# A change to a kernel

A Trainium2 kernel in Tile. Each change is traced through the code before it is run; then its result is given, and at the end why.

## The inputs

From the reference program:

~~~python
D_MODEL = 1024
BATCH = 1
SEQ = 1024
DEPTH = 1
MEM_LEN = 256
N_MIXERS = 4
GROUP_WIDTH = D_MODEL // N_MIXERS
DIL_HEADS = 4
DIL_HEAD_DIM = GROUP_WIDTH // DIL_HEADS
DIL_BRANCHES = ((128, 1), (512, 4), (2048, 16))
ATTN_BLOCK = 128
RET_HEADS = 4
RET_DK = GROUP_WIDTH // RET_HEADS
RET_DV = GROUP_WIDTH // RET_HEADS
RET_CHUNK = 128
GLA_HEADS = 4
GLA_DV = GROUP_WIDTH // GLA_HEADS
GLA_DK = GLA_DV // 2
GLA_GATE_RANK = 16
GLA_TAU = 16.0
GLA_CHUNK = 64
S5_CH = 16
S5_GROUPS = GROUP_WIDTH // S5_CH
S5_STATE = 64
S5_DT_MIN = 1e-3
S5_DT_MAX = 1e-1
MEM_HEADS = 4
MEM_HEAD_DIM = D_MODEL // MEM_HEADS
D_FF = (8 * D_MODEL + 767) // 768 * 256
DEEPNORM_ALPHA = (2 * DEPTH) ** 0.25
DEEPNORM_BETA = (8 * DEPTH) ** -0.25
LN_EPS = 1e-5
NEG_INF = -1e30
D_IN = sum(IN_SIZES)
kernel_name = 'hybrid_dilated_ret_gla_s5_block'
_first_inputs = setup_inputs
_narrow_inputs = setup_inputs
~~~

The reference program's inputs, by name, type and shape:

~~~text
x: float32 [1, 1024, 1024]
mem: float32 [1, 256, 1024]
w_in: float32 [1, 1024, 2832]
ret_gn_g: float32 [1, 256]
gla_w_gate: float32 [1, 16, 128]
gla_b_gate: float32 [1, 128]
gla_gn_g: float32 [1, 256]
s5_a_re: float32 [1, 16, 64]
s5_a_im: float32 [1, 16, 64]
s5_log_dt: float32 [1, 16]
s5_b_re: float32 [1, 16, 64, 16]
s5_b_im: float32 [1, 16, 64, 16]
s5_c_re: float32 [1, 16, 16, 64]
s5_c_im: float32 [1, 16, 16, 64]
s5_d: float32 [1, 16, 16]
s5_w_glu: float32 [1, 256, 256]
s5_b_glu: float32 [1, 256]
w_mix_out: float32 [1, 1024, 1024]
ln_mix_g: float32 [1, 1024]
ln_mix_b: float32 [1, 1024]
w_mem_q: float32 [1, 1024, 1024]
w_mem_kv: float32 [1, 1024, 2048]
w_mem_o: float32 [1, 1024, 1024]
ln_mem_g: float32 [1, 1024]
ln_mem_b: float32 [1, 1024]
w_ff_gate: float32 [1, 1024, 2816]
w_ff_up: float32 [1, 1024, 2816]
w_ff_down: float32 [1, 2816, 1024]
ln_ff_g: float32 [1, 1024]
ln_ff_b: float32 [1, 1024]
~~~

## The kernel

This version passes the check below. Parts that the changes do not touch are left out, as marked.

~~~python
import math
from contextlib import ExitStack
import numpy as np
import concourse.bass as bass
import concourse.tile as tile
from concourse import mybir
F32 = mybir.dt.float32
F32R = mybir.dt.float32r
I32 = mybir.dt.int32
U8 = mybir.dt.uint8
AF = mybir.ActivationFunctionType
ALU = mybir.AluOpType
PSUM = bass.MemoryType.PSUM
P = 128
S = 1024
NT = S // P
D = 1024
KC = D // P
DFF = 2816
NFF = DFF // P
# ... lines 21 to 60 stand in the diff
        mm(out, l[0], r[1], start=False, stop=False)
        mm(out, l[1], r[0], start=False, stop=stop)
# ... lines 63 to 71 stand in the diff
        t = self.small(s + "t", [P, n])
        nc.vector.tensor_scalar(out=y.bitcast(I32), in0=v.bitcast(I32), scalar1=1, scalar2=None,
                                op0=ALU.logical_shift_right)
        nc.vector.tensor_scalar(out=y.bitcast(I32), in0=y.bitcast(I32), scalar1=-1.0, scalar2=1597463007.0,
                                op0=ALU.mult, op1=ALU.add)
        for _ in range(3):
            nc.vector.tensor_tensor(out=t, in0=y, in1=y, op=ALU.mult)
            nc.vector.tensor_tensor(out=t, in0=t, in1=v, op=ALU.mult)
            nc.vector.tensor_scalar(out=t, in0=t, scalar1=-0.5, scalar2=1.5, op0=ALU.mult, op1=ALU.add)
            nc.vector.tensor_tensor(out=y, in0=y, in1=t, op=ALU.mult)
# ... lines 82 to 88 stand in the diff
        st = self.small("lnst", [P, 2, 6])
        for i in range(2):
            nc.vector.bn_stats(out=st[:, i, :], in_=x[:, i * 512:(i + 1) * 512])
        mv = self.small("lnmv", [P, 2])
        nc.vector.bn_aggr(out=mv, in_=st.rearrange("p a b -> p (a b)"))
        v = self.small("lnv", [P, 1])
        nc.vector.tensor_scalar(out=v, in0=mv[:, 1:2], scalar1=EPS, scalar2=None, op0=ALU.add)
        rs = self.rsqrt(v, 1, "ln")
        nc.vector.scalar_tensor_tensor(out=x, in0=x, scalar=mv[:, 0:1], in1=g, op0=ALU.subtract, op1=ALU.mult)
        nc.vector.scalar_tensor_tensor(out=x, in0=x, scalar=rs, in1=b, op0=ALU.mult, op1=ALU.add)
    def transpose_x(self, x, dst, tt):
        nc = self.nc
        c0 = (tt % 4) * P
        for q in range(2):
            ps = self.ps.tile([P, 4, P], F32, tag="tr", name=self.nm("xt"), bufs=2)
# ... lines 104 to 106 left out
            for kp in range(2):
                o = 2 * q + kp
                src = ps[:, 2 * kp:2 * kp + 2, :]
                hi = dst[0][o].rearrange("p (k t) -> p k t", k=2)[:, :, c0:c0 + P]
                lo = dst[1][o].rearrange("p (k t) -> p k t", k=2)[:, :, c0:c0 + P]
                self.split(hi, lo, src)
    def new_xT(self, s):
        return [[self.big(s, F32R) for _ in range(4)] for _ in range(2)]
    @staticmethod
    def kT(xT, k):
        return [xT[i][k // 2][:, (k % 2) * 512:(k % 2) * 512 + 512] for i in range(2)]
    def mem_kv(self):
# ... lines 119 to 126 stand in the diff
            m[1].append(lo)
        def mem(k):
            return [m[i][k // 4][:, (k % 4) * 256:(k % 4) * 256 + 256] for i in range(2)]
        self.KT = [[self.big("KT", F32R) for _ in range(2)] for _ in range(2)]
        self.V = [[self.big("V", F32R) for _ in range(2)] for _ in range(2)]
        for f in range(8):
            w = self.loadw(self.a["w_kT"][f])
            ps = self.ps.tile([P, 256], F32, tag="ps", name=self.nm("kt"))
            for k in range(KC):
                self.mm3(ps, [x[:, k * P:(k + 1) * P] for x in w], mem(k), k == 0, k == KC - 1)
            sl = slice((f % 4) * 256, (f % 4) * 256 + 256)
            self.split(self.KT[0][f // 4][:, sl], self.KT[1][f // 4][:, sl], ps)
        for cg in range(2):
            ps = [self.ps.tile([P, 512], F32, tag="ps", name=self.nm("v")) for _ in range(2)]
            for kp in range(4):
                w = self.loadw(self.a["w_v"][cg, kp])
                for kk in range(2):
                    k = 2 * kp + kk
                    for mt in range(2):
                        self.mm3(ps[mt], [x[:, mt * P:(mt + 1) * P] for x in mem(k)],
                                 [x[:, kk * 512:(kk + 1) * 512] for x in w], k == 0, k == KC - 1)
            for mt in range(2):
                sl = slice(cg * 512, (cg + 1) * 512)
                self.split(self.V[0][mt][:, sl], self.V[1][mt][:, sl], ps[mt])
    def token_major(self, wname, lhs, tts, g, b, then=None):
        nc = self.nc
        for cgs in ((0,), (1,), (2, 3)):
            w = {cg: [self.loadw(self.a[wname][cg, i]) for i in range(2)] for cg in cgs}
            for tt in tts:
                for cg in cgs:
                    ps = self.ps.tile([P, 256], F32, tag="ps", name=self.nm("tm"))
                    for k in range(KC):
                        r = [x[:, (k % 4) * 256:(k % 4) * 256 + 256] for x in w[cg][k // 4]]
                        self.mm3(ps, lhs(k, tt), r, k == 0, k == KC - 1)
                    o = self.X[tt][:, cg * 256:(cg + 1) * 256]
                    nc.vector.scalar_tensor_tensor(out=o, in0=o, scalar=ALPHA, in1=ps, op0=ALU.mult, op1=ALU.add)
                if 3 in cgs:
                    self.layer_norm(self.X[tt], g, b)
                    if then:
                        then(tt)
    def mix(self, y):
# ... lines 168 to 174 stand in the diff
            return [x[:, (tt % 4) * P:(tt % 4 + 1) * P] for x in self.kT(y[tt // 4], k)]
        def then(tt):
            if tt == 3:
                xT[0] = self.new_xT("x1T")
                for t in range(4):
                    self.transpose_x(self.X[t], xT[0], t)
        self.token_major("w_mix", lhs, range(NT), g, b, then)
        return xT
    def mem_heads(self, xT):
        nc = self.nc
        oT = [[], []]
        for h in range(4):
# ... lines 187 to 189 left out
                ps = self.ps.tile([P, 512], F32, tag="ps", name=self.nm("q"))
# ... lines 191 to 194 left out
            for tp in range(2):
                ps = self.ps.tile([P, 2, 256], F32, tag="ps", name=self.nm("s"))
                for t in range(2):
                    c0 = (2 * tp + t) * P
# ... lines 199 to 216 left out
            pT = [self.big("pT", F32R) for _ in range(2)]
            for mt in range(2):
                ps = self.ps.tile([P, 4, P], F32, tag="tr", name=self.nm("pt"), bufs=2)
# ... lines 220 to 226 left out
                ps = self.ps.tile([P, 512], F32, tag="ps", name=self.nm("pv"))
# ... lines 228 to 235 left out
    def mem_out(self, oT, hf, g, b, then=None):
# ... lines 237 to 255 left out
    def ffn(self, xT, out):
# ... lines 257 to 259 left out
        for fs in groups:
            hT = []
            for f in fs:
                acc = {}
# ... lines 264 to 266 left out
                        ps = self.ps.tile([P, 512], F32, tag="ps", name=self.nm("gu"))
# ... lines 268 to 271 left out
                hh, hl = self.big("hTh", F32R), self.big("hTl", F32R)
                for hf in range(2):
# ... lines 274 to 276 left out
                    sl = slice(hf * 512, (hf + 1) * 512)
# ... lines 278 to 280 left out
            first, last = fs is groups[0], fs is groups[-1]
            for tt in range(NT):
                for nh in range(2):
                    ps = self.ps.tile([P, 512], F32, tag="ps", name=self.nm("dn"))
                    for i in range(len(hT)):
                        self.mm3(ps, [x[:, tt * P:(tt + 1) * P] for x in hT[i]],
                                 [x[:, nh * 512:(nh + 1) * 512] for x in wd[i]], i == 0, i == len(hT) - 1)
                    o = self.X[tt][:, nh * 512:(nh + 1) * 512]
                    if first:
# ... lines 290 to 293 left out
                if last:
                    self.layer_norm(self.X[tt], g, b)
                    nc.sync.dma_start(out[tt], self.X[tt])
# ... lines 297 to 303 stand in the diff
            sl = slice(hf * 512, (hf + 1) * 512)
            self.split(self.xh[k][:, sl], self.xl[k][:, sl], raw[:, sl])
    def xm(self, k, sl):
        return [self.xh[k][:, sl], self.xl[k][:, sl]]
    def proj_first(self, ps0):
        nc = self.nc
        self.load_x()
        acc = [[ps0.tile([P, 512], F32, tag="p0", name=self.nm("p0")) for _ in range(2)] for _ in range(4)]
        for kp in range(4):
            self.load_xk(2 * kp, nc.scalar)
            w = self.loadw(self.a["w_p0"][kp])
            self.load_xk(2 * kp + 1, nc.scalar)
            for kk in range(2):
                k = 2 * kp + kk
                for f in range(4):
# ... lines 319 to 352 stand in the diff
        w = [self.loadw(self.a[name][i][:, :min(c, KC - c * i) * n], min(c, KC - c * i) * n)
             for i in range(-(-KC // c))]
        out = [self.big(s) for _ in range(2)]
        for tt in range(NT):
            ps = self.ps.tile([P, n], F32, tag="ps", name=self.nm(s))
            for k in range(KC):
                self.mm3(ps, self.xm(k, slice(tt * P, (tt + 1) * P)),
                         [x[:, (k % c) * n:(k % c + 1) * n] for x in w[k // c]], k == 0, k == KC - 1)
            self.copy(out[tt // 4][:, (tt % 4) * 256:(tt % 4 + 1) * 256], ps[:, :256])
            if n > 256:
                self.copy(self.glow[:, tt, :], ps[:, 256:])
        return [out[tt // 4][:, (tt % 4) * 256:(tt % 4 + 1) * 256] for tt in range(NT)]
    def dilated(self, f, q, k, v):
        nc = self.nc
        Z = []
        for h in range(2):
            z = self.big("Z")
            nc.sync.dma_start(z, self.a["dil_bias"][2 * f + h])
            Z.append(z)
        pb, tb = [self.big("dp") for _ in range(2)], [self.big("dpT") for _ in range(2)]
# ... lines 373 to 387 stand in the diff
                                               scale=0.125, scalar=-3e38, op0=ALU.add, op1=ALU.max, accum_out=m)
                nc.vector.tensor_scalar(out=m, in0=m, scalar1=-1.0, scalar2=None, op0=ALU.mult)
                nc.scalar.activation(out=p[:, :n], in_=p[:, :n], func=AF.Exp, bias=m, scale=1.0,
                                     accum_out=l[:, h:h + 1])
                for b0 in range(0, i + 1, 4):
                    b1 = min(i + 1, b0 + 4)
                    t = self.ps.tile([P, 4, P], F32, tag="tr", name=self.nm("dt"), bufs=2)
# ... lines 395 to 407 stand in the diff
        return y
    def silu_gate(self, g, gn):
        nc = self.nc
        for f in range(2):
            for hf in range(2):
                x = g[f][:, hf * 512:(hf + 1) * 512]
                t = self.half("gate")
# ... lines 415 to 418 left out
    def head_norm(self, o, gate, y, tt, scale=None):
# ... lines 420 to 432 left out
        if scale is not None:
            nc.vector.tensor_tensor(out=rs, in0=rs, in1=scale[0], op=ALU.mult)
        on = self.half("hn")
        for h in range(4):
            nc.vector.tensor_scalar(out=on[:, h * 64:(h + 1) * 64], in0=o[h], scalar1=mv[:, h, 0:1],
                                    scalar2=rs[:, h:h + 1], op0=ALU.subtract, op1=ALU.mult)
        t = self.ps.tile([P, 4, P], F32, tag="tr", name=self.nm("hy"), bufs=2)
        for f in range(2):
            nc.tensor.transpose(t[:, f, :], on[:, f * P:(f + 1) * P], self.ident)
            sl = slice(tt * P, (tt + 1) * P)
            nc.vector.tensor_tensor(out=y[f][:, sl], in0=t[:, f, :], in1=gate[f][:, sl], op=ALU.mult)
# ... lines 444 to 455 stand in the diff
            t = self.ps.tile([P, 4, P], F32, tag="tr", name=self.nm("rk"), bufs=2)
            for f in range(2):
                nc.tensor.transpose(t[:, f, :], k[f][:, tt * P:(tt + 1) * P], self.ident)
            o = kdt[tt // 4][:, (tt % 4) * 256:(tt % 4 + 1) * 256]
            nc.vector.tensor_tensor(out=o.rearrange("p (h d) -> p h d", h=4),
                                    in0=t[:, :2, :].rearrange("p a (b d) -> p (a b) d", b=2),
                                    in1=kd.unsqueeze(2).to_broadcast([P, 4, 64]), op=ALU.mult)
# ... lines 463 to 470 left out
        for tt in range(NT):
            sl = slice(tt * P, (tt + 1) * P)
# ... lines 473 to 491 left out
    def gla(self, q, k, v, g):
        nc = self.nc
        gate = self.silu_gate(g, self.gn_gla)
        gT = self.big("glowT")
        for i in range(2):
            t = self.ps.tile([P, 4, P], F32, tag="tr", name=self.nm("gt"), bufs=2)
            for j in range(4):
                nc.tensor.transpose(t[:16, j, :], self.glow[:, 4 * i + j, :], self.ident)
            self.copy(gT[:16, i * 512:(i + 1) * 512], t[:16].rearrange("p a b -> p (a b)"))
        wg, bg = self.gla_w, self.gla_b
        la, b = self.big("la"), self.big("lb")
        for i in range(2):
            ps = self.ps.tile([P, 512], F32, tag="ps", name=self.nm("gz"))
            sl = slice(i * 512, (i + 1) * 512)
            nc.tensor.matmul(ps, wg, gT[:16, sl], start=True, stop=True)
            z = self.half("gz")
            nc.scalar.activation(out=z, in_=ps, func=AF.Abs, bias=bg, scale=1.0)
# ... lines 509 to 524 stand in the diff
                                           op0=ALU.mult, op1=ALU.mult)
# ... lines 526 to 530 left out
        dcy = self.small("gdcy", [P, 16], bufs=1)
        nc.scalar.activation(out=dcy, in_=b3[:, :, 63], func=AF.Exp, scale=1.0 / 16)
        nc.vector.tensor_tensor(out=la.rearrange("p (c n) -> p c n", n=64), in0=bl.to_broadcast([P, 16, 64]),
                                in1=b3, op=ALU.subtract)
        nc.scalar.activation(out=la, in_=la, func=AF.Exp, scale=1.0 / 16)
        nc.vector.tensor_tensor(out=kd, in0=la, in1=k, op=ALU.mult)
        kdt = self.big("gkdt")
        for i in range(2):
            t = self.ps.tile([P, 4, P], F32, tag="tr", name=self.nm("gk"), bufs=2)
            for j in range(4):
                c = (4 * i + j) * P
                nc.tensor.transpose(t[:, j, :], kd[:, c:c + P], self.ident)
# ... lines 543 to 549 stand in the diff
            u = (c % 2) * 512 + tt * 64
# ... lines 551 to 555 left out
            nc.vector.scalar_tensor_tensor(out=R[:, c * 64 + 64:c * 64 + 128], in0=R[:, c * 64:c * 64 + 64],
                                           scalar=dcy[:, c:c + 1], in1=U[:, u:u + 64],
# ... lines 558 to 564 stand in the diff
            for h in range(4):
                r = slice(64 * (h // 2), 64 * (h // 2) + 64)
                nc.tensor.matmul(s[:, h // 2, (h % 2) * P:(h % 2 + 1) * P], ke[r, sl], qi[h % 2][r, sl],
                                 start=True, stop=True)
            w = att[:, (tt % 2) * 512:(tt % 2) * 512 + 512]
            nc.vector.copy_predicated(out=w.rearrange("p (a n) -> p a n", a=2),
                                      mask=self.gla_mask.rearrange("p (a n) -> p a n", a=2), data=s[:, :, :256])
            o = self.ps.tile([P, 2, 512], F32, tag="pd", name=self.nm("go"), bufs=2)
            oh = [o[:, h // 2, (h % 2) * 64:(h % 2) * 64 + 64] for h in range(4)]
            for h in range(4):
                r = slice(64 * (h // 2), 64 * (h // 2) + 64)
                nc.tensor.matmul(oh[h], w[:, h * P:(h + 1) * P], v[tt][:, h * 64:(h + 1) * 64],
                                 start=True, stop=False)
                for e in range(2):
                    c = 2 * tt + e
                    nc.tensor.matmul(oh[h][64 * e:64 * e + 64], qi[h % 2][r, c * 64:c * 64 + 64],
                                     R[r, c * 64:c * 64 + 64], start=False, stop=True,
                                     tile_position=(64 * (h // 2), 64 * e))
            self.head_norm(oh, gate, y, tt)
        return y
# ... lines 585 to 591 stand in the diff
        v.tensor_scalar(out=k, in0=x, scalar1=1.4426950408889634, scalar2=M, op0=ALU.mult, op1=ALU.add)
        v.tensor_scalar(out=k, in0=k, scalar1=M, scalar2=None, op0=ALU.subtract)
        v.scalar_tensor_tensor(out=r, in0=k, scalar=-0.693359375, in1=x, op0=ALU.mult, op1=ALU.add)
        v.scalar_tensor_tensor(out=r, in0=k, scalar=2.12194440e-4, in1=r, op0=ALU.mult, op1=ALU.add)
# ... lines 596 to 609 stand in the diff
        v.tensor_tensor(out=ph, in0=ph, in1=sn, op=ALU.add)
        v.tensor_scalar(out=sn, in0=ph, scalar1=M, scalar2=M, op0=ALU.add, op1=ALU.subtract)
        v.tensor_tensor(out=ph, in0=ph, in1=sn, op=ALU.subtract)
        v.scalar_tensor_tensor(out=cs, in0=ph, scalar=-1.0, in1=ph, op0=ALU.mult, op1=ALU.max)
        self.nc.scalar.activation(out=sn, in_=ph, func=AF.Sin, scale=6.283185)
        self.nc.scalar.activation(out=cs, in_=cs, func=AF.Sin, scale=-6.283185, bias=self.halfpi)
# ... lines 616 to 622 stand in the diff
        dt = self.exp_precise(dt, 8, "xa")
# ... lines 624 to 626 left out
        v.tensor_scalar(out=k, in0=k, scalar1=M, scalar2=None, op0=ALU.subtract)
        c1 = 6.28125
        c2 = float(np.float32(np.round((2 * math.pi - c1) * 2 ** 20) / 2 ** 20))
        c3 = 2 * math.pi - c1 - c2
        for c in (c1, c2, c3):
            v.scalar_tensor_tensor(out=th, in0=k, scalar=-c, in1=th, op0=ALU.mult, op1=ALU.add)
        v.tensor_scalar(out=f, in0=th, scalar1=0.15915494309189535, scalar2=None, op0=ALU.mult)
        fh, fl = t("fh", 8), t("fl", 8)
# ... lines 635 to 643 left out
        ph, sn, cs = t("ph", 8, 9), t("sn", 8, 9), t("cs", 8, 9)
        bc = lambda x: x.unsqueeze(2).to_broadcast([P, 8, 9])
# ... lines 646 to 654 left out
        v.reciprocal(out=den, in_=den)
# ... lines 656 to 674 left out
        c0 = [t("c0r", 8, 32), t("c0i", 8, 32)]
# ... lines 676 to 681 left out
        self.s5 = dict(pr=pr, pi=pi, rp=rp, fh=fh, fl=fl, bb=bb, c=[cr, ci], c0=c0)
    def s5_powers(self, src, t0, j0, neg, s):
        nc, v = self.nc, self.nc.vector
        pr, pi = [self.s5[q][:, j0:j0 + 4, t0:t0 + 8].unsqueeze(3).to_broadcast([P, 4, 8, 16]) for q in ("pr", "pi")]
        xr, xi = [src[i][:, j0:j0 + 4, :].unsqueeze(2).to_broadcast([P, 4, 8, 16]) for i in range(2)]
        out = []
        for i in range(2):
# ... lines 689 to 691 left out
            v.tensor_tensor(out=a4, in0=pr, in1=(xr, xi)[i], op=ALU.mult)
# ... lines 693 to 699 stand in the diff
                if i == 0:
                    v.tensor_tensor(out=o, in0=a4[r], in1=b4[r], op=ALU.subtract)
                elif neg:
                    v.scalar_tensor_tensor(out=o, in0=a4[r], scalar=-1.0, in1=b4[r], op0=ALU.mult, op1=ALU.subtract)
                else:
                    v.tensor_tensor(out=o, in0=a4[r], in1=b4[r], op=ALU.add)
            out.append(w)
        return out
    def s5_half(self, h):
        nc, v = self.nc, self.nc.vector
        B = self.s5b
        j0 = 4 * h
        su = self.su[h]
        su3 = su.rearrange("p (s c) -> p s c", c=P)
        Dt = []
        for jj in range(4):
# ... lines 716 to 722 stand in the diff
            Dt.append(d3)
        W = self.s5_powers(self.s5["bb"], 0, j0, False, B["W"])
        Cp = self.s5_powers(self.s5["c"], 1, j0, True, B["C"])
        Vw = []
        for i in range(2):
            o = B["V"][i]
            for b in range(2):
                t = self.ps.tile([P, 4, P], F32, tag="tr", name=self.nm("sV"), bufs=2)
                for q in range(4):
                    c = (4 * b + q) * P
                    nc.tensor.transpose(t[:, q, :], W[i][:, c:c + P], self.ident)
                self.copy(o[:, b * 512:(b + 1) * 512], t.rearrange("p a b -> p (a b)"))
            Vw.append(o)
        kp = self.ps.tile([P, 4, 2, 32], F32, tag="ps", name=self.nm("sK"))
        for jj in range(4):
            for dd in range(2):
                for i in range(2):
                    c = (2 * jj + dd) * P
                    nc.tensor.matmul(kp[:, jj, dd, :], W[i][:, c:c + P], self.s5["c0"][i][:, j0 + jj, :],
# ... lines 742 to 745 left out
        ph, rot = B["t"], B["rot"]
        r3 = lambda q: q.rearrange("p (j c) -> p j c", c=P)
# ... lines 748 to 754 stand in the diff
                for dd in range(2):
# ... lines 756 to 758 left out
        z, zz = B["z"], ph
        zr, zi, ta, tb = r3(z[:, :512]), r3(z[:, 512:]), r3(zz[:, :512]), r3(zz[:, 512:])
        tt = lambda o, a, b, op: v.tensor_tensor(out=o, in0=a, in1=b, op=op)
        tt(zr, cs, vp[0], ALU.mult)
        tt(ta, sn, vp[1], ALU.mult)
# ... lines 764 to 779 left out
        lo, hi = slice(0, P - 1), slice(1, P)
# ... lines 781 to 786 left out
        X = [xr, xi]
        C4d = [q.rearrange("p (j t i) -> p j t i", j=4, t=8) for q in Cp]
        g2 = B["g"][h]
        for tq in range(2):
            yp = self.ps.tile([P, 4, P], F32, tag="ps", name=self.nm("sy"))
# ... lines 792 to 796 left out
            for t in range(4):
                for i in range(2):
                    for jj in range(4):
                        nc.tensor.matmul(yp[32 * jj:32 * jj + 32, t, :], C4d[i][:, jj, 4 * tq + t, :],
                                         X[i][:, jj, :], start=False, stop=i == 1 and t == 3, tile_position=(0, 32 * jj))
            sl = slice(tq * 512, (tq + 1) * 512)
            yv, u = self.half("s5y"), self.half("s5u")
            v.scalar_tensor_tensor(out=yv, in0=su[:, sl], scalar=self.s5d[:, h:h + 1],
# ... lines 805 to 809 left out
            v.scalar_tensor_tensor(out=g2[:, sl], in0=u, scalar=1.0, in1=yv, op0=ALU.add, op1=ALU.mult)
        return g2
    def s5_glu(self, g2):
        nc, v = self.nc, self.nc.vector
        y = [self.big("yd") for _ in range(2)]
        for f in range(2):
            gq = self.s5b["C"][f]
            v.tensor_scalar(out=gq, in0=g2[f], scalar1=0.25, scalar2=None, op0=ALU.mult)
            for tq in range(2):
                sl = slice(tq * 512, (tq + 1) * 512)
                ps = self.ps.tile([P, 512], F32, tag="ps", name=self.nm("glu"))
                for k in range(2):
                    nc.tensor.matmul(ps, self.wglu[:, k, f * P:(f + 1) * P], g2[k][:, sl], start=k == 0, stop=k == 1)
                th = self.half("s5t")
                nc.scalar.activation(out=th, in_=ps, func=AF.Tanh, bias=self.bglu[:, f:f + 1], scale=0.25)
                v.scalar_tensor_tensor(out=y[f].rearrange("p (c t) -> p t c", t=8)[:, 4 * tq:4 * tq + 4, :],
                                       in0=th.rearrange("p (t c) -> p t c", c=P), scalar=1.0,
                                       in1=gq[:, sl].rearrange("p (t c) -> p t c", c=P), op0=ALU.add, op1=ALU.mult)
# ... lines 828 to 865 stand in the diff
        rv = self.proj_v("w_rv", "rv", 256)
        rq = [self.proj_fm(6 + i, "rq") for i in range(2)]
        rg = [self.proj_fm(10 + i, "rg") for i in range(2)]
        yb = self.retention(rq, rk, rv, rg)
        return ya + yb + yc + yd
    def split_y(self, y):
        out = [self.new_xT("yT"), self.new_xT("yT")]
        for hf in range(2):
            for k in (0, 1, 4, 5, 6, 7, 2, 3):
                h, l = self.kT(out[hf], k)
                self.split(h, l, y[k][:, hf * 512:(hf + 1) * 512])
# ... lines 877 to 893 stand in the diff
    return np.concatenate([w[k * P:(k + 1) * P, c0:c0 + n] for k in ks], axis=1)
def tables():
# ... lines 896 to 901 left out
    f["dil_bias"] = np.stack(z)
# ... lines 903 to 905 left out
    order = [lg[h] for h in (0, 2, 1, 3)]
    hh = 2 * np.arange(2)[None, :] + np.arange(P)[:, None] // 64
# ... lines 908 to 916 left out
def host(i):
# ... lines 918 to 927 left out
    for nm, src in (("w_mix", "w_mix_out"), ("w_o", "w_mem_o")):
        w = np.asarray(i[src])[0]
        f[nm] = np.stack([np.stack([chunks_k(w, c * 256, 256, range(4 * h, 4 * h + 4)) for h in range(2)])
                          for c in range(4)])
    for nm, src in (("w_q", "w_mem_q"), ("w_gate", "w_ff_gate"), ("w_up", "w_ff_up")):
        w = np.asarray(i[src])[0]
        f[nm] = np.stack([chunks_k(w, t * P, P, range(KC)) for t in range(w.shape[1] // P)])
    f["w_down"] = np.asarray(i["w_ff_down"])[0].reshape(NFF, P, D)
    for nm in ("ln_mix", "ln_mem", "ln_ff"):
        for s in ("_g", "_b"):
            f[nm + s] = np.broadcast_to(np.asarray(i[nm + s])[0], (P, D))
    f["ident"] = np.eye(P, dtype=np.float32)
# ... lines 940 to 948 stand in the diff
    f["w_dv"] = np.stack([chunks_k(wdv, 0, 272, [min(k, KC - 1) for k in range(3 * h, 3 * h + 3)]) for h in range(3)])
    for n in ("gv", "rv"):
        f["w_" + n] = np.stack([chunks_k(w, o[n], 256, range(4 * h, 4 * h + 4)) for h in range(2)])
# ... lines 952 to 955 left out
    f["s5a"] = np.concatenate([st(are), st(aim), st(np.repeat(ldt[:, None], 64, axis=1))], axis=1)
    f["s5bc"] = np.concatenate([st(br), st(bi), st(cr.transpose(0, 2, 1)), st(ci.transpose(0, 2, 1))], axis=1)
# ... lines 958 to 974 left out
~~~

## The check

Each version is built for the chip and then run in the instruction-level simulator with its race detector on. The run must end, and the outputs must be finite and agree with the reference within bounds. A version can fail by a data race, a semaphore race, a deadlock, NaN or inf, wrong values, a read of memory that it has not written, or a refusal by the build. The simulator fills memory that was never written with NaN and refuses most reads of bytes that still belong to an earlier tile. Tile gives a tile its slot at its first write; tiles of one tag take their slots in the order in which the code first writes them, while other ready work may be reordered; a deadlock over slots is found when the kernel is built.

## Change 1, to the kernel above

~~~diff
--- before.py
+++ after.py
@@ -21,40 +21,50 @@
 ALPHA = 2.0 ** 0.25
 EPS = 1e-5
 WCH = 1024
-C4 = 35
+C4 = 38
 class Kernel:
     def __init__(self, ctx, tc, a):
         self.tc, self.nc, self.a, self.es = tc, tc.nc, a, ctx
         self.c4 = ctx.enter_context(tc.tile_pool(name="c4", bufs=C4))
-        self.wp = ctx.enter_context(tc.tile_pool(name="wp", bufs=4))
         self.cst = ctx.enter_context(tc.tile_pool(name="cst", bufs=1))
         self.sp = ctx.enter_context(tc.tile_pool(name="sp", bufs=4))
         self.n = 0
+        self.touch = None
         self.alt = 0
         self.ident = self.const("ident", [P, P])
     def nm(self, s):
         self.n += 1
         return f"{s}{self.n}"
-    def const(self, name, shape, dt=F32):
-        t = self.cst.tile(shape, dt, tag=name, name=self.nm(name))
+    def const(self, name, shape, dt=F32, pool=None):
+        t = (pool or self.cst).tile(shape, dt, tag=name, name=self.nm(name))
         self.nc.sync.dma_start(t, self.a[name])
         return t
     def big(self, s, dt=F32):
-        return self.c4.tile([P, 1024], dt, tag="c4", name=self.nm(s))
+        t = self.c4.tile([P, 1024], dt, tag="c4", name=self.nm(s))
+        i = self.nc.gpsimd.memset(t[:, 0:2], 0.0)
+        if self.touch is not None:
+            self.tc.add_manual_dep(i.ins, self.touch.ins.name, mybir.DependencyInfo(
+                mybir.DependencyClass.NoSync, mybir.DependencyReason.DATA), reason="allocation order")
+        self.touch = i
+        return t
     def half(self, s, dt=F32):
         return self.sp.tile([P, 512], dt, tag="t2", name=self.nm(s))
     def small(self, s, shape, dt=F32, bufs=4):
         return self.sp.tile(shape, dt, tag=s, name=self.nm(s), bufs=bufs)
     def split(self, hi, lo, src):
-        self.nc.scalar.copy(out=hi, in_=src)
+        self.last_split = self.nc.scalar.copy(out=hi, in_=src)
         self.nc.vector.tensor_tensor(out=lo, in0=src, in1=hi.bitcast(F32), op=ALU.subtract)
     def loadw(self, src, n=1024, eng=None):
-        raw = self.wp.tile([P, WCH], F32, tag="wraw", name=self.nm("wraw"), bufs=2)
+        raw = self.wp.tile([P, WCH], F32, tag="wraw", name=self.nm("wraw"), bufs=self.wb[0])
         (eng or self.nc.sync).dma_start(raw[:, :n], src)
-        hi = self.wp.tile([P, WCH], F32R, tag="whi", name=self.nm("whi"))
-        lo = self.wp.tile([P, WCH], F32R, tag="wlo", name=self.nm("wlo"))
+        hi = self.wp.tile([P, WCH], F32R, tag="whi", name=self.nm("whi"), bufs=self.wb[1])
+        lo = self.wp.tile([P, WCH], F32R, tag="wlo", name=self.nm("wlo"), bufs=self.wb[1])
         self.split(hi[:, :n], lo[:, :n], raw[:, :n])
         return hi[:, :n], lo[:, :n]
+    def gate(self, ins, anchor):
+        self.tc.add_manual_dep(ins.ins, anchor.ins.name, mybir.DependencyInfo(
+            mybir.DependencyClass.Sync, mybir.DependencyReason.DATA), reason="late")
+        return ins
     def mm3(self, out, l, r, start, stop):
         mm = self.nc.tensor.matmul
         mm(out, l[0], r[0], start=start, stop=False)
@@ -63,9 +73,8 @@
     def copy(self, out, in_):
         self.alt ^= 1
         if self.alt:
-            self.nc.scalar.copy(out=out, in_=in_)
-        else:
-            self.nc.vector.tensor_copy(out, in_)
+            return self.nc.scalar.copy(out=out, in_=in_)
+        return self.nc.vector.tensor_copy(out, in_)
     def rsqrt(self, v, n, s):
         nc = self.nc
         y = self.small(s + "y", [P, n])
@@ -82,7 +91,7 @@
         return y
     def bcast_row(self, name):
         t = self.big(name)
-        self.nc.sync.dma_start(t, self.a[name])
+        self.gate(self.nc.sync.dma_start(t, self.a[name]), self.last)
         return t
     def layer_norm(self, x, g, b):
         nc = self.nc
@@ -119,8 +128,8 @@
         nc = self.nc
         m = [[], []]
         for i in range(2):
-            raw = self.wp.tile([P, WCH], F32, tag="wraw", name=self.nm("wraw"), bufs=2)
-            nc.sync.dma_start(raw[:, :1024], self.a["memT"][i])
+            raw = self.wp.tile([P, WCH], F32, tag="wraw", name=self.nm("wraw"), bufs=self.wb[0])
+            self.gate(nc.sync.dma_start(raw[:, :1024], self.a["memT"][i]), self.last)
             hi, lo = self.big("memh", F32R), self.big("meml", F32R)
             self.split(hi, lo, raw[:, :1024])
             m[0].append(hi)
@@ -168,7 +177,7 @@
         nc = self.nc
         self.X = [self.big("X") for _ in range(NT)]
         for tt in range(NT):
-            nc.sync.dma_start(self.X[tt], self.a["x"][tt])
+            self.gate(nc.sync.dma_start(self.X[tt], self.a["x"][tt]), self.last)
         g, b = self.bcast_row("ln_mix_g"), self.bcast_row("ln_mix_b")
         xT = [None, None]
         def lhs(k, tt):
@@ -297,7 +306,7 @@
     def load_x(self):
         self.xh, self.xl = [None] * KC, [None] * KC
     def load_xk(self, k, eng):
-        raw = self.wp.tile([P, WCH], F32, tag="wraw", name=self.nm("xraw"), bufs=2)
+        raw = self.wp.tile([P, WCH], F32, tag="wraw", name=self.nm("xraw"), bufs=self.wb[0])
         eng.dma_start(raw[:, :1024], self.a["xT"][k])
         self.xh[k], self.xl[k] = self.big("xh", F32R), self.big("xl", F32R)
         for hf in range(2):
@@ -319,34 +328,60 @@
                     for hf in range(2):
                         self.mm3(acc[f][hf], [x[:, kk * 512 + f * P:kk * 512 + (f + 1) * P] for x in w],
                                  self.xm(k, slice(hf * 512, (hf + 1) * 512)), k == 0, k == KC - 1)
-        self.su, self.dq = [], []
+        self.su, g = [], []
         for f in range(2):
             t = self.big("su")
             for hf in range(2):
                 o = t.rearrange("p (s c) -> p s c", c=P)[:, :, hf * 64:(hf + 1) * 64]
-                self.copy(o, acc[f][hf].rearrange("p (c s) -> p s c", s=8))
+                self.s5_anchor = self.copy(o, acc[f][hf].rearrange("p (c s) -> p s c", s=8))
             self.su.append(t)
-        for f in range(2):
-            self.dq.append(self.split_new("dq", acc[2 + f]))
-    def split_new(self, s, acc):
-        t = [self.big(s, F32R) for _ in range(2)]
+        for f in (2, 3):
+            t = self.big("gqk")
+            for hf in range(2):
+                self.copy(t[:, hf * 512:(hf + 1) * 512], acc[f][hf])
+            g.append(t)
+        return g
+    def stack(self, s, acc):
+        nc = self.nc
+        res = []
+        for h in range(2):
+            r, o = slice(64 * h, 64 * h + 64), slice(64 - 64 * h, 128 - 64 * h)
+            a = self.big(s + "h", F32R)
+            b = self.big(s + "l", F32R) if s == "k" else a
+            for hf in range(2):
+                sl = slice(hf * 512, (hf + 1) * 512)
+                src, hi = acc[hf][r], a[r, sl].bitcast(F32)
+                nc.scalar.copy(out=a[r, sl], in_=src)
+                if s == "k":
+                    nc.scalar.copy(out=a[o, sl], in_=src)
+                    nc.vector.tensor_tensor(out=b[r, sl], in0=src, in1=hi, op=ALU.subtract)
+                nc.vector.tensor_tensor(out=b[o, sl], in0=src, in1=hi, op=ALU.subtract)
+            res.append((a, b))
+        return res
+    def fm(self, i, evac):
+        w = self.loadw(self.a["w_fm"][i])
+        acc = []
         for hf in range(2):
-            sl = slice(hf * 512, (hf + 1) * 512)
-            self.split(t[0][:, sl], t[1][:, sl], acc[hf])
-        return t
-    def proj_fm(self, i, s, split=False):
-        w = self.loadw(self.a["w_fm"][i])
-        t = [self.big(s, F32R) for _ in range(2)] if split else self.big(s)
-        for hf in range(2):
-            ps = self.ps.tile([P, 512], F32, tag="ps", name=self.nm(s))
+            ps = self.ps.tile([P, 512], F32, tag="ps", name=self.nm("fm"))
             for k in range(KC):
                 self.mm3(ps, [x[:, k * P:(k + 1) * P] for x in w], self.xm(k, slice(hf * 512, (hf + 1) * 512)),
                          k == 0, k == KC - 1)
-            sl = slice(hf * 512, (hf + 1) * 512)
-            if split:
-                self.split(t[0][:, sl], t[1][:, sl], ps)
-            else:
-                self.copy(t[:, sl], ps)
+            acc.append(ps)
+            if evac:
+                evac(hf, ps)
+        return acc
+    def proj_fm(self, i, s):
+        t = self.big(s)
+        def evac(hf, ps):
+            self.last = self.copy(t[:, hf * 512:(hf + 1) * 512], ps)
+        self.fm(i, evac)
+        return t
+    def proj_su(self, i):
+        t = self.big("su")
+        def evac(hf, ps):
+            o = t.rearrange("p (s c) -> p s c", c=P)[:, :, hf * 64:(hf + 1) * 64]
+            self.last = self.copy(o, ps.rearrange("p (c s) -> p s c", s=8))
+        self.fm(i, evac)
         return t
     def proj_v(self, name, s, n):
         c = 4 if n == 256 else 3
@@ -373,15 +408,16 @@
         y = self.big("ya")
         for i in range(NT):
             n = (i + 1) * P
-            o = self.ps.tile([P, 2, 64], F32, tag="ps", name=self.nm("do"))
             l = self.small("dl", [P, 2])
+            on = self.small("don", [P, P], bufs=2)
             for h in range(2):
                 hh = 2 * f + h
-                r = slice(64 * h, 64 * h + 64)
                 s = self.ps.tile([P, 1024], F32, tag="pd", name=self.nm("ds"), bufs=2)
                 for c0 in range(0, n, 512):
                     c1 = min(n, c0 + 512)
-                    self.mm3(s[:, c0:c1], [x[r, i * P:(i + 1) * P] for x in q], [x[r, c0:c1] for x in k], True, True)
+                    for j in range(2):
+                        nc.tensor.matmul(s[:, c0:c1], q[h][0][:, i * P:(i + 1) * P], k[h][j][:, c0:c1],
+                                         start=j == 0, stop=j == 1)
                 p, pT = pb[h], tb[h]
                 m = self.small("dm", [P, 1])
                 nc.vector.tensor_tensor_reduce(out=p[:, :n], in0=s[:, :n], in1=Z[h][:, 1024 - n:],
@@ -395,13 +431,13 @@
                     for b in range(b0, b1):
                         nc.tensor.transpose(t[:, b - b0, :], p[:, b * P:(b + 1) * P], self.ident)
                     self.copy(pT[:, b0 * P:b1 * P], t[:, :b1 - b0, :].rearrange("p a b -> p (a b)"))
+                o = self.ps.tile([P, 64], F32, tag="tr", name=self.nm("do"), bufs=2)
                 for b in range(i + 1):
-                    nc.tensor.matmul(o[:, h, :], pT[:, b * P:(b + 1) * P], v[b][:, hh * 64:(hh + 1) * 64],
+                    nc.tensor.matmul(o, pT[:, b * P:(b + 1) * P], v[b][:, hh * 64:(hh + 1) * 64],
                                      start=b == 0, stop=b == i)
-            nc.vector.reciprocal(out=l, in_=l)
-            on = self.small("don", [P, P], bufs=2)
-            nc.vector.tensor_tensor(out=on.rearrange("p (h e) -> p h e", h=2), in0=o,
-                                    in1=l.unsqueeze(2).to_broadcast([P, 2, 64]), op=ALU.mult)
+                nc.vector.reciprocal(out=l[:, h:h + 1], in_=l[:, h:h + 1])
+                nc.vector.tensor_scalar(out=on[:, h * 64:(h + 1) * 64], in0=o, scalar1=l[:, h:h + 1], scalar2=None,
+                                        op0=ALU.mult)
             t = self.ps.tile([P, 4, P], F32, tag="tr", name=self.nm("dy"), bufs=2)
             nc.tensor.transpose(t[:, 0, :], on, self.ident)
             self.copy(y[:, i * P:(i + 1) * P], t[:, 0, :])
@@ -444,12 +480,12 @@
     def retention(self, q, k, v, g):
         nc = self.nc
         dec = self.big("rdec")
-        nc.sync.dma_start(dec[:, :526], self.a["ret_dec"])
+        self.gate(nc.sync.dma_start(dec[:, :526], self.a["ret_dec"]), self.last)
         kd, g128, sc = dec[:, 512:516], dec[:, 516:518], (dec[:, 518:522], dec[:, 522:526])
         gate = self.silu_gate(g, self.gn_ret)
         U = self.ps.tile([P, 1024], F32, tag="pd", name=self.nm("rU"), bufs=2)
         R = self.big("R")
-        nc.gpsimd.memset(R[:, :128], 0.0)
+        self.gate(nc.gpsimd.memset(R[:, :128], 0.0), self.last)
         y = [self.big("yb") for _ in range(2)]
         kdt = [self.big("kdt") for _ in range(2)]
         for tt in range(NT - 1):
@@ -509,16 +545,16 @@
             nc.scalar.activation(out=z, in_=z, func=AF.Exp, scale=-1.0)
             nc.scalar.activation(out=z, in_=z, func=AF.Ln, bias=1.0, scale=1.0)
             nc.vector.tensor_scalar(out=la[:, sl], in0=ps, scalar1=bg, scalar2=0.0, op0=ALU.add, op1=ALU.min)
-            nc.vector.tensor_tensor(out=la[:, sl], in0=la[:, sl], in1=z, op=ALU.subtract)
+            anchor = nc.vector.tensor_tensor(out=la[:, sl], in0=la[:, sl], in1=z, op=ALU.subtract)
         rst = self.big("grst")
-        nc.gpsimd.memset(rst, 1.0)
+        self.gate(nc.gpsimd.memset(rst, 1.0), anchor)
         nc.gpsimd.memset(rst.rearrange("p (c n) -> p c n", n=64)[:, :, 0:1], 0.0)
         nc.vector.tensor_tensor_scan(out=b, data0=rst, data1=la, initial=0.0, op0=ALU.mult, op1=ALU.add)
         eb = rst
         qi, ke, kd = [self.big("qi") for _ in range(2)], None, la
         nc.scalar.activation(out=eb, in_=b, func=AF.Exp, scale=1.0 / 16)
         for i in range(2):
-            nc.gpsimd.memset(qi[i], 0.0)
+            self.gate(nc.gpsimd.memset(qi[i], 0.0), anchor)
         for h in range(4):
             r = slice(32 * h, 32 * h + 32)
             nc.vector.scalar_tensor_tensor(out=qi[h % 2][r], in0=q[r], scalar=32.0 ** -0.5, in1=eb[r],
@@ -543,7 +579,7 @@
             self.copy(kdt[:, i * 512:(i + 1) * 512], t.rearrange("p a b -> p (a b)"))
         U = self.ps.tile([P, 1024], F32, tag="pd", name=self.nm("gU"), bufs=2)
         R = self.big("gR")
-        nc.gpsimd.memset(R[:, :64], 0.0)
+        self.gate(nc.gpsimd.memset(R[:, :64], 0.0), anchor)
         for c in range(15):
             r = slice(64 * (c % 2), 64 * (c % 2) + 64)
             tt = c // 2
@@ -558,7 +594,7 @@
                                            op0=ALU.mult, op1=ALU.add)
         y = [self.big("yc") for _ in range(2)]
         att = self.big("gatt")
-        nc.gpsimd.memset(att, 0.0)
+        self.gate(nc.gpsimd.memset(att, 0.0), anchor)
         for tt in range(NT):
             sl = slice(tt * P, (tt + 1) * P)
             s = self.ps.tile([P, 2, 512], F32, tag="pd", name=self.nm("gs"), bufs=2)
@@ -585,7 +621,7 @@
     def exp_precise(self, x, n, s):
         nc = self.nc
         v = nc.vector
-        t = lambda q: self.small(s + q, [P, n], bufs=1)
+        t = lambda q: self.cf.tile([P, n], F32, tag=s + q, name=self.nm(s))
         k, r, p = t("k"), t("r"), t("p")
         M = 12582912.0
         v.tensor_scalar(out=x, in0=x, scalar1=-100.0, scalar2=88.72283, op0=ALU.max, op1=ALU.min)
@@ -596,14 +632,16 @@
         v.tensor_scalar(out=p, in0=r, scalar1=1.0 / 5040, scalar2=None, op0=ALU.mult)
         for c in (1.0 / 720, 1.0 / 120, 1.0 / 24, 1.0 / 6, 0.5, 1.0):
             v.scalar_tensor_tensor(out=p, in0=p, scalar=c, in1=r, op0=ALU.add, op1=ALU.mult)
-        e = self.small(s + "e", [P, n], I32, bufs=1)
+        e = self.cf.tile([P, n], I32, tag=s + "e", name=self.nm("s5e"))
         v.tensor_scalar(out=k, in0=k, scalar1=-127.0, scalar2=127.0, op0=ALU.max, op1=ALU.min)
         v.tensor_scalar(out=e, in0=k, scalar1=127.0, scalar2=8388608.0, op0=ALU.add, op1=ALU.mult)
         v.scalar_tensor_tensor(out=p, in0=p, scalar=1.0, in1=e.bitcast(F32), op0=ALU.add, op1=ALU.mult)
         return p
-    def sincos(self, ph, m, fh, fl, sn, cs):
+    def sincos(self, ph, m, fh, fl, sn, cs, anchor=None):
         v, M = self.nc.vector, 12582912.0
-        v.tensor_tensor(out=ph, in0=fh, in1=m, op=ALU.mult)
+        ins = v.tensor_tensor(out=ph, in0=fh, in1=m, op=ALU.mult)
+        if anchor is not None:
+            self.gate(ins, anchor)
         v.tensor_scalar(out=sn, in0=ph, scalar1=M, scalar2=M, op0=ALU.add, op1=ALU.subtract)
         v.tensor_tensor(out=ph, in0=ph, in1=sn, op=ALU.subtract)
         v.tensor_tensor(out=sn, in0=fl, in1=m, op=ALU.mult)
@@ -616,7 +654,7 @@
     def s5_setup(self):
         nc = self.nc
         v = nc.vector
-        t = lambda q, *sh: self.small("s5" + q, [P] + list(sh), bufs=1)
+        t = lambda q, *sh: self.cf.tile([P] + list(sh), F32, tag="s5" + q, name=self.nm("s5"))
         are, aim, dt = self.s5a[:, 0:8], self.s5a[:, 8:16], t("dt", 8)
         M = 12582912.0
         v.tensor_copy(dt, self.s5a[:, 16:24])
@@ -693,7 +731,7 @@
             v.tensor_tensor(out=b4, in0=pi, in1=(xi, xr)[i], op=ALU.mult)
             w4 = w.rearrange("p (j t i) -> p j t i", j=4, t=8)
             for g in range(2):
-                nc.gpsimd.memset(w4[64 * g:64 * g + 64, :, :, 16 - 16 * g:32 - 16 * g], 0.0)
+                self.gate(nc.gpsimd.memset(w4[64 * g:64 * g + 64, :, :, 16 - 16 * g:32 - 16 * g], 0.0), self.s5_anchor)
             for g in range(2):
                 r = slice(64 * g, 64 * g + 64)
                 o = w4[r, :, :, 16 * g:16 * g + 16]
@@ -716,7 +754,7 @@
             d = B["D"][jj]
             d3 = d.rearrange("p (s c) -> p s c", c=P)
             for dl in range(1, 4):
-                nc.gpsimd.memset(d3[32 * dl:32 * dl + 32, 0:dl, :], 0.0)
+                self.gate(nc.gpsimd.memset(d3[32 * dl:32 * dl + 32, 0:dl, :], 0.0), self.s5_anchor)
             for dl in range(4):
                 (nc.sync if dl % 2 else nc.scalar).dma_start(
                     d3[32 * dl:32 * dl + 32, dl:, :], su3[32 * jj:32 * jj + 32, 0:8 - dl, :])
@@ -748,7 +786,7 @@
         sn, cs = r3(rot[:, :512]), r3(rot[:, 512:])
         bc = lambda q: self.s5[q][:, j0:j0 + 4].unsqueeze(2).to_broadcast([P, 4, P])
         m8 = self.s5m[:, :P].unsqueeze(1).to_broadcast([P, 4, P])
-        self.sincos(r3(ph[:, :512]), m8, bc("fh"), bc("fl"), sn, cs)
+        self.sincos(r3(ph[:, :512]), m8, bc("fh"), bc("fl"), sn, cs, self.s5_anchor)
         vp = [self.ps.tile([P, 4, P], F32, tag="ps", name=self.nm("sv")) for _ in range(2)]
         for i in range(2):
             for jj in range(4):
@@ -828,38 +866,39 @@
         return y
     def consts(self):
         nc = self.nc
-        self.s5a = self.const("s5a", [P, 24])
-        self.s5m = self.const("s5m", [P, P + 9])
-        self.s5bc = self.const("s5bc", [P, 512])
-        self.sml = self.const("smallv", [P, 9])
+        self.s5a = self.const("s5a", [P, 24], pool=self.cf)
+        self.s5m = self.const("s5m", [P, P + 9], pool=self.cf)
+        self.s5bc = self.const("s5bc", [P, 512], pool=self.cf)
+        self.sml = self.const("smallv", [P, 9], pool=self.cf)
         s = self.sml
         self.s5d, self.gn_ret, self.gn_gla, self.gla_b = s[:, 0:2], s[:, 4:6], s[:, 6:8], s[:, 8:9]
         self.bglu = self.small("bglu", [P, 2], bufs=1)
         nc.vector.tensor_scalar(out=self.bglu, in0=s[:, 2:4], scalar1=0.5, scalar2=None, op0=ALU.mult)
-        self.wglu = self.const("w_glu", [P, 2, 256])
-        self.gla_w = self.const("gla_w", [16, P])
+        self.wglu = self.const("w_glu", [P, 2, 256], pool=self.cf)
+        self.gla_w = self.const("gla_w", [16, P], pool=self.cf)
         m = self.half("gm")
         nc.sync.dma_start(m, self.a["gla_mask"])
-        self.gla_mask = self.cst.tile([P, 512], U8, tag="gmask", name="gmask")
+        self.gla_mask = self.cf.tile([P, 512], U8, tag="gmask", name="gmask")
         nc.vector.tensor_copy(self.gla_mask, m)
         self.halfpi = self.small("halfpi", [P, 1], bufs=1)
         nc.vector.memset(self.halfpi, math.pi / 2)
-        self.glow = self.cst.tile([P, NT, 16], F32, tag="glow", name="glow")
-    def front(self):
+        self.glow = self.cf.tile([P, NT, 16], F32, tag="glow", name="glow")
+    def front(self, gq, gk):
         self.consts()
         self.s5_setup()
-        self.s5b = {n: [self.big("s5" + n) for _ in range(c)] for n, c in
-                    (("D", 4), ("W", 2), ("C", 2), ("V", 2), ("g", 2))}
+        self.s5b = {n: [self.big("s5" + n) for _ in range(c)] for n, c in (("D", 4), ("W", 2), ("C", 2))}
         for n in ("t", "rot", "z"):
             self.s5b[n] = self.big("s5" + n)
+        for n in ("V", "g"):
+            self.s5b[n] = [self.big("s5" + n) for _ in range(2)]
+        dv = self.proj_v("w_dv", "dv", 272)
         g2 = [self.s5_half(h) for h in range(2)]
         yd = self.s5_glu(g2)
-        dv = self.proj_v("w_dv", "dv", 272)
-        ya = [self.dilated(0, self.dq[0], self.dq[1], dv)]
-        q, k = self.proj_fm(0, "dq", True), self.proj_fm(1, "dk", True)
+        q, k = [self.stack(n, self.fm(i, None)) for i, n in enumerate("qk")]
+        ya = [self.dilated(0, q, k, dv)]
+        gv = self.proj_v("w_gv", "gv", 256)
+        q, k = [self.stack(n, self.fm(2 + i, None)) for i, n in enumerate("qk")]
         ya.append(self.dilated(1, q, k, dv))
-        gq, gk = self.proj_fm(2, "gq"), self.proj_fm(3, "gk")
-        gv = self.proj_v("w_gv", "gv", 256)
         gog = [self.proj_fm(4 + i, "gog") for i in range(2)]
         yc = self.gla(gq, gk, gv, gog)
         rk = [self.proj_fm(8 + i, "rk") for i in range(2)]
@@ -877,17 +916,25 @@
         return out
     def pool(self, ctx, **tags):
         return ctx.enter_context(self.tc.tile_pool(name=self.nm("ps"), bufs=tags["bufs"], space=PSUM))
+    def psum(self, ctx, bufs):
+        return ctx.enter_context(self.tc.tile_pool(name=self.nm("ps"), bufs=bufs, space=PSUM))
+    def sbuf(self, ctx, bufs):
+        return ctx.enter_context(self.tc.tile_pool(name=self.nm("sb"), bufs=bufs))
     def run(self, out, only_front=False):
         with ExitStack() as c:
-            self.proj_first(self.pool(c, bufs=8))
+            self.wp, self.wb = self.sbuf(c, 1), (2, 3)
+            self.cf = self.sbuf(c, 1)
+            with ExitStack() as c1:
+                first = self.proj_first(self.psum(c1, 8))
+            with ExitStack() as c1:
+                self.ps = self.psum(c1, 2)
+                y = self.front(*first)
+                if only_front:
+                    return y
+                self.mem_kv()
         with ExitStack() as c:
-            self.ps = self.pool(c, bufs=2)
-            y = self.front()
-            if only_front:
-                return y
-            self.mem_kv()
-        with ExitStack() as c:
-            self.ps = self.pool(c, bufs=6)
+            self.wp, self.wb = self.sbuf(c, 1), (3, 4)
+            self.ps = self.psum(c, 6)
             x2T = self.memory(self.mix(self.split_y(y)))
             self.ffn(x2T, out)
 def chunks_k(w, c0, n, ks):
@@ -940,9 +987,10 @@
     w = np.asarray(i["w_in"])[0]
     o = dict(dq=0, dk=256, dv=512, rq=768, rk=1024, rv=1280, rg=1536, gq=1792, gk=1920, gv=2048, glow=2304,
              gog=2320, su=2576)
-    w0 = np.concatenate([w[:, o["su"]:o["su"] + 256], w[:, o["dq"]:o["dq"] + P], w[:, o["dk"]:o["dk"] + P]], axis=1)
+    o["su0"], o["su1"] = o["su"], o["su"] + P
+    w0 = np.concatenate([w[:, o[n]:o[n] + P] for n in ("su0", "su1", "gq", "gk")], axis=1)
     f["w_p0"] = np.stack([chunks_k(w0, 0, 512, (2 * p, 2 * p + 1)) for p in range(4)])
-    cols = [o["dq"] + P, o["dk"] + P] + [o[n] + t * P for n, c in (("gq", 1), ("gk", 1), ("gog", 2), ("rq", 2),
+    cols = [o["dq"], o["dk"], o["dq"] + P, o["dk"] + P] + [o[n] + t * P for n, c in (("gog", 2), ("rq", 2),
                                                                    ("rk", 2), ("rg", 2)) for t in range(c)]
     f["w_fm"] = np.stack([chunks_k(w, c, P, range(KC)) for c in cols])
     wdv = np.concatenate([w[:, o["dv"]:o["dv"] + 256], w[:, o["glow"]:o["glow"] + 16]], axis=1)
~~~

### Trace

1. Hunks in order.
- `C4` goes from 35 to 38. `wp` becomes per-phase and `const` takes a pool. `big` adds a GpSimd `memset(t[:, 0:2])`, chained NoSync. `loadw` takes its bufs from `wb`. `gate` is new.
- `copy` returns its instruction.
- `bcast_row`, `mem_kv`, `mix`: DMAs gated on `self.last`.
- `load_xk`: `wraw` bufs from `wb[0]`.
- `proj_first` returns two `gqk` tiles. New are `stack`, `fm` (tag `ps`) and an uncalled `proj_su`.
- `dilated`: two K=128 matmuls replace `mm3`; `o` moves to tag `tr`; normalisation is per head.
- `retention`, `gla`, `s5_powers`, `s5_half`, `sincos`: gates on `last`, `anchor`, `s5_anchor`.
- `exp_precise`, `s5_setup`, `consts`: tiles move to `cf`.
- `front` is reordered; `run` nests its pools; `host` reorders `w_p0` and `w_fm`.

2. Names before use. `wp`, `wb` and `cf` are set in `run` before `proj_first`. `s5_anchor` is set in `proj_first`. `self.last` is first set by `proj_fm(4 + i, "gog")`, ahead of `retention`, `mem_kv`, `mix` and every `bcast_row`. Each anchor precedes its gated instruction in code, so the gate edges run with the code and form no cycle.

3. Weight indices. `cols` is dq, dk, dq+128, dk+128, gog×2, rq×2, rk×2, rg×2. `fm(0)`/`fm(1)` give q, k for heads 0 and 1, and `fm(2)`/`fm(3)` for heads 2 and 3. Indices 4, 6, 8 and 10 match `gog`, `rq`, `rk` and `rg`. `w0` blocks 2 and 3 are gq and gk, copied by `for f in (2, 3)` and passed as `front(*first)`. `glow` is written by `proj_v("w_dv", "dv", 272)`, still ahead of `gla`.

4. `stack` values. For h=0, r is 0:64 and o is 64:128; h=1 swaps them.
- For q, `b is a`: rows r get hi of the head and rows o get `src - hi`.
- For k, `a` holds hi in both halves and `b` holds lo in both.
- `q[h][0]` against `k[h][0]` gives qh·kh + ql·kh; against `k[h][1]` it gives qh·kl + ql·kl. The sum is the full product.
- Both `hf` trips cover all 128 partitions × 1024 columns, so the matmuls read only written bytes.

Each `tensor_tensor` has one PSUM input and one SBUF input. The Trainium skill's "VectorE: DVE Perf Modes" ties the quadrant hang to two SBUF inputs, which this operand pair does not have. ScalarE and VectorE read one `acc` tile, and Tile serialises that same-bank pair.

5. `dilated` by hand. At i=0, n=128: one chunk, start on j=0, stop on j=1. At i=4, n=640: chunks 0:512 and 512:640, each in its own bank with its own start. At i=7: two full banks. Can tag `tr`, with 2 slots, jam now that `o` shares it? At i=7, h=0 the tiles are `t`(b0=0), `t`(b0=4), then `o`. Each `t` is freed by its `copy` into `pT`, and `o` is created after both. `o` is freed by the `tensor_scalar`, which of `l` needs only `l[:, h]`, written by `accum_out` and then by the `reciprocal`. Heads 0 and 1 fill `on[:, 0:64]` and `on[:, 64:128]` before the transpose. Here each `tr` tile has its last reader in code before another is requested, so a request waits only on earlier readers.

6. PSUM in the front: `ps` 2 banks, `tr` 2, `pd` 2×2, total 8. `fm(i, None)` holds both `ps` slots until `stack` reads them, and `stack` asks for no PSUM.

7. `c4` slots, now taken at the `big` call through the memset.
- x 16 + su 2 + gqk 2 + s5b 15 + dv 2 = 37.
- `yd` wants 2 with 1 free; `su[0]` is released after `s5_half(0)`, earlier in code.
- First `dilated`: 16+2+2+2 (x, gqk, dv, yd) + 6 (q 2, k 4) + 7 (Z 2, dp 2, dpT 2, ya) = 35.
- Second `dilated` adds ya 1 and gv 2: exactly 38, which fits.
- `gla`: 26 held, plus glowT, la, lb, grst, qi 2, gkdt, gR, yc 2, gatt = 37. The lines that set `ke` are left out.
- `mix`: KT/V 8 + yT 16 + X 8 + g, b 2 = 34, once `split_y` has freed the 8 y tiles. At tt=3 `new_xT` needs 8. The first-half yT's 8 are last read at tt=3 of group (2, 3), before `then`, so the count returns to 34.
- The bodies of `memory` and `ffn` are partly left out.

The touch chain follows code order, so each printed request waits only on earlier readers.

8. `wb`. The front has 3 slots each for `whi` and `wlo`. `proj_v` with n=272 holds ⌈8/3⌉ = 3 chunks together, and the other printed front users hold 1 or 2. The back has 4, and `token_major` group (2, 3) holds 4. Both fit exactly.

9. SBUF, against the roughly 208 KiB (212,992 B) per partition that the Trainium skill's "SBUF — State Buffer" gives as usable.
- Back phase: c4 155,648 + wp 11×4096 = 45,056 + ident 512 + t2 8,192 + don 1,024 = 210,432.
- Printed smalls at 32 B padding: lnst 256; lnmv, lnv, lny, lnt, dl, dm 128 each; gdcy 64; bglu and halfpi 32 each; 1,152 in all. The total is 211,584, leaving 1,408 B.
- The smalls of `head_norm` and `mem_heads` are left out, so the sum cannot be finished. The printed part fits, provided the back `wp` reuses the closed front `wp` and `cf`.
- Front phase: c4 grows by 12 KiB and wp shrinks from 40 to 32 KiB, a net 4 KiB over the passing layout; the `cf` tiles only move.

10. The touch memset. It writes SBUF only, which is legal for GpSimd. Could its zeros land after the real data? The later DMA, copy or memset overlaps columns 0:2 of the same tile, and Tile orders that write-after-write with a semaphore. `grst` gets touch, ones, then strided zeros, all tracked overlaps. For `xh`, `xl`, `yT`, q and k tiles the memset's output dtype is `F32R`. Whether GpSimd may memset that dtype, the Trainium skill does not say; this question stays open. A touch waiting for a slot waits on readers earlier in code, and the gated S5 memsets precede the `yd` touch.

11. Weighing. No printed line gives a certain fault: values, indices, PSUM banks and slot counts all close. The possible faults, in the order they would be met, are a build refusal of the `F32R` memset, a space refusal from the 1,408 B margin, and a slot deadlock in the omitted back-phase lines. The riskiest new access that can be traced is the cross-half write in `stack`, closed by `nc.vector.tensor_tensor(out=b[o, sl], in0=src, in1=hi, op=ALU.subtract)` filling the last rows the matmul reads. The forecast is a pass, with a build refusal as the close alternative.

Verdict before the run: it passes the check (chance of passing: 45 in 100).

### Result

The version was refused by the build.

~~~text
AssertionError: memset: ap has dtype dt.float32r, which MEMSET cannot write (the compiler back end fails NEFF generation with NCC_IXCG864, an ISA check); memset a float32 bitcast of the access pattern instead, ap.bitcast(dt.float32), which fills it with the constant's float32 bits (a float32r matmul truncates the low 12 mantissa bits of whatever the tile holds)
  line 928, in run: first = self.proj_first(self.psum(c1, 8))
  line 322, in proj_first: self.load_xk(2 * kp, nc.scalar)
  line 311, in load_xk: self.xh[k], self.xl[k] = self.big("xh", F32R), self.big("xl", F32R)
  line 44, in big: i = self.nc.gpsimd.memset(t[:, 0:2], 0.0)
~~~

## Trying a fix

Step 10 left open the point that the build now decides: `big` at line 44 calls `memset(t[:, 0:2], 0.0)` on the `F32R` tile `xh` from line 311, and MEMSET cannot write float32r. A repair can give the memset a float32 view of the same bytes, as the message proposes.

~~~diff
--- before.py
+++ after.py
@@ -42,5 +42,5 @@
     def big(self, s, dt=F32):
         t = self.c4.tile([P, 1024], dt, tag="c4", name=self.nm(s))
-        i = self.nc.gpsimd.memset(t[:, 0:2], 0.0)
+        i = self.nc.gpsimd.memset(t[:, 0:2].bitcast(F32), 0.0)
         if self.touch is not None:
             self.tc.add_manual_dep(i.ins, self.touch.ins.name, mybir.DependencyInfo(
~~~

The bitcast keeps the address, the two columns and the tracked overlap, so every `big` tile still takes its slot at the touch; both dtypes have 4 bytes, and `stack` already uses `.bitcast(F32)` on such slices. For plain float32 tiles the view changes nothing. The refusal came at the first `F32R` tile, so faults behind it stay possible: the 1,408 B space margin, slot deadlocks in left-out lines, or a race at a gate. A pass is somewhat likelier than not. Chance of passing: 56 in 100.

The patched version was refused by the build.

~~~text
ValueError: Not enough space for pool "sb3" with 13.03125 kb per partition, max_allocated=0 in MemoryType.SB. There was 12.09375 kb per partition left
  Pool allocated at kernel.py:922
  line 1019, in kernel: with tile.TileContext(nc) as tc, ExitStack() as ctx:
~~~

### A second try, on top of the first

The first fault is gone: the float32 view was accepted, and a space fault that it hid now shows. `nm` numbers `ident` 1, the front `wp` pool 2 and `cf` 3, so "sb3" is `cf`. It wants 13.03125 KiB where 12.09375 are left, 0.9375 too many. Beside it stand `C4 = 38`, 152 KiB, and, from `(2, 3)`, 2 + 3 + 3 weight tiles of 4 KiB, 32 KiB. Step 9 treated `cf` as tiles that only move and never set its total against the front's remainder. A repair must free 960 B in the front alone. Cutting `C4` would meet step 7's count of exactly 38, and cutting `whi` or `wlo` would meet `proj_v`'s three chunks. `wraw` needs only one slot: each raw tile ends with its own split.

~~~diff
--- before.py
+++ after.py
@@ -923,5 +923,5 @@
     def run(self, out, only_front=False):
         with ExitStack() as c:
-            self.wp, self.wb = self.sbuf(c, 1), (2, 3)
+            self.wp, self.wb = self.sbuf(c, 1), (1, 3)
             self.cf = self.sbuf(c, 1)
             with ExitStack() as c1:
~~~

The front `wp` falls to 28 KiB, leaving 16.09375 KiB for `cf`'s 13.03125. The back `wp` wants 44 KiB of the 32 + 12.09375 that the closed pools return, so it fits by 96 B. One `wraw` slot cannot jam: each printed user splits its tile before asking for another, though loads overlap less. Slot deadlocks in left-out back-phase lines, or a race at a gate or between reused pools, may still show; a pass is somewhat likelier than not. Chance of passing: 62 in 100.

The patched version passed the check.

The run confirms that one `wraw` slot makes `cf` fit, and that the order does not jam. The two patches together cure both refusals and give up the second front `wraw` slot; the back keeps 3. "in the front alone" is too narrow: bytes cut from `c4` or `sp`, which are open in both phases, would also count towards the shortfall. Nor do the "closed pools return" the whole 32 + 12.09375 KiB: with this patch the closed `wp` and `cf` return 28 + 13.03125 KiB, and the other 3.0625 KiB was unallocated. The patched version was not run on a chip.

## Why change 1 failed

Two rules decide, and both come from the build. MEMSET cannot write a float32r access pattern. Before the change `big` held no memset: the printed writes to its `F32R` tiles were those of `split`, and the printed memsets targeted `F32` tiles such as `grst` and `gatt`.

The second rule lay behind the first: the pools open at one time must fit the partition together. The front opens `c4`, `cst`, `sp`, `wp` and `cf` side by side, so a larger `c4` has to come out of spare room or out of another open pool. The change added three `c4` tiles, 12 KiB, and took two weight tiles, 8 KiB, from the front. The passing kernel had 35 `c4` slots, 4 KiB less in these two pools together. One `wraw` tile fewer gives back that 4 KiB, more than the shortfall.

On a chip. The build refuses this version, so no program exists and nothing reaches a chip.

The trace in hindsight. Step 10 named the operand, "the memset's output dtype is `F32R`", and then wrote "this question stays open". Step 11 claimed "No printed line gives a certain fault" and forecast a pass at 45 in 100, although it listed a refusal of the `F32R` memset first among the possible faults. Step 10's opening, "It writes SBUF only, which is legal for GpSimd", settles the memory space alone and not the dtype. The printed code gave no precedent for such a memset.

The dtype did not decide the result alone: with it mended, space refused the build. The sums of steps 7 and 9 recount correctly (37, 35, 38; 210,432, 1,152, 211,584). Step 9 saw "a net 4 KiB over the passing layout" but added up the back phase only, and closed the front with "the `cf` tiles only move". The front was the phase that overflowed. Step 11 tied its space risk to "the 1,408 B margin", which belongs to the back phase and leaves out some smalls; by the space message, 96 B are left once the back `wp` is placed.

To carry over. When an instruction is added to an allocation helper that takes a dtype argument, list every dtype its callers pass and check the instruction against each. A memset of a `float32r` access pattern is refused; a memset of its `bitcast(F32)`, as the message proposes, is accepted. When one pool grows, total each phase's open pools separately, since a margin in one phase says nothing about another.
